# A change to a kernel

A Trainium2 kernel in raw Bass. Each change is traced through the code before it is run; then its result is given, and at the end why.

## The inputs

From the reference program:

~~~python
D_MODEL = 1024
BATCH = 1
SEQ = 256
DEPTH = 2
GRID_W = 64
N_EVEN = (DEPTH + 1) // 2
N_ODD = DEPTH // 2
D_FF = 4 * D_MODEL
NORM_EPS = 1e-6
SSD_HEAD_DIM = 64
SSD_WIDTH = D_MODEL
SSD_HEADS = SSD_WIDTH // SSD_HEAD_DIM
SSD_GROUPS = 2
SSD_STATE = 128
SSD_CONV = 5
SSD_CHUNK = 128
SSD_CONV_CH = SSD_WIDTH + 2 * SSD_GROUPS * SSD_STATE
NA_HEAD_DIM = 64
NA_WIDTH = D_MODEL
NA_HEADS = NA_WIDTH // NA_HEAD_DIM
NA_KH_MAX = 8
NA_KW = 16
AB_IN = SSD_WIDTH + SSD_CONV_CH + 2 * SSD_HEADS + 3 * NA_WIDTH
AB_MIX = SSD_WIDTH + NA_WIDTH
ML_HEADS = 8
ML_DV = 2 * D_MODEL // ML_HEADS
ML_DK = ML_DV // 2
ML_CHUNK = 128
ML_WIDTH = ML_HEADS * ML_DV
ML_QK = ML_HEADS * ML_DK
ML_IN = 2 * ML_QK + 2 * ML_WIDTH + 4 * ML_HEADS
_first_inputs = first_inputs
_narrow_inputs = first_inputs
DEPTH_2 = 1
N_MEM = 256
BRANCH_W = D_MODEL // 2
N_BRANCH = 3
MIX_W = N_BRANCH * BRANCH_W
FOX_HD = 64
FOX_HEADS = BRANCH_W // FOX_HD
FOX_W = FOX_HEADS * FOX_HD
Q_BLOCK = 128
S5_W = BRANCH_W
def setup_inputs(seed=0):
    out = dict(first_inputs(seed))
    for name, value in second_inputs(seed + 1).items():
        if name != "x":
            out[name + "_2"] = value
    return out
def setup_inputs(seed=0):
    import zlib
    import numpy as np
    out = dict(_drawn_inputs(seed))
    spreads = {}
    factors = {'norm_mix_2': 5.436,
     'fox_qnorm_2': 8.0,
     'fox_knorm_2': 8.0,
     's5_a_re_2': 64.0,
     's5_a_im_2': 49.024,
     's5_b_re_2': 64.0,
     's5_b_im_2': 64.0,
     's5_c_re_2': 64.0,
     's5_c_im_2': 64.0,
     's5_log_dt_2': 52.608,
     's5_b_glu_2': 64.0,
     'hg_onorm_2': 8.0,
     'norm_x_2': 8.0,
     'norm_mem_2': 8.0,
     'x_qnorm_2': 8.0,
     'x_knorm_2': 8.0,
     'norm_ffn_2': 16.251}
    for name, (base, spread) in spreads.items():
        noise = np.random.default_rng([zlib.crc32(name.encode()), seed]).standard_normal(out[name].shape)
        drawn = base * np.exp(spread * noise) if base else spread * noise
        out[name] = jnp.asarray(drawn.astype(out[name].dtype))
    for name, factor in factors.items():
        out[name] = (out[name] * factor).astype(out[name].dtype)
    return out
~~~

## The kernel

This version passes the check below. Parts that the changes do not touch are left out, as marked.

~~~python
from contextlib import ExitStack
import numpy as np
import concourse.bass as bass
from concourse import mybir
F32 = mybir.dt.float32
BF16 = mybir.dt.bfloat16
F32R = mybir.dt.float32r
I32 = mybir.dt.int32
ALU = mybir.AluOpType
ACT = mybir.ActivationFunctionType
AX = mybir.AxisListType.X
P = 128
TOK = 256
TT = TOK // P
D = 1024
KD = D // P
CK = 4
CN = 512
HI = 3
# ... lines 20 to 22 left out
RING = 7
# ... lines 24 to 40 left out
PRODUCTS = [
# ... lines 42 to 54 left out
     + groups("tok", 3080, 3592) + groups("tok", 0, 1536) + groups("tok", 3592, 4104)
     + groups("tok", 6152, 7176) + groups("tok", 5128, 6152) + groups("tok", 4104, 5128)),
    ("glu", "s5_w_glu_2", 0, 4, groups("feat", 0, 512)),
    ("hg_out", "w_branch_2", 0, 4, groups("tok", 0, D)),
    ("s5_out", "w_branch_2", 0, 4, groups("tok", 0, D)),
    ("fox_out", "w_branch_2", 0, 4, groups("tok", 0, D)),
    ("mix_out", "w_out_2", 0, KD, groups("tok", 0, D)),
    ("xq", "xq_2", 0, KD, groups("feat", 0, D)),
    ("xo", "xo_2", 0, KD, groups("tok", 0, D)),
    ("gate_up", "w_gate_up_2", 0, KD,
     [("feat", [256 * j, 256 * j + P, FF2T * P + 256 * j, FF2T * P + 256 * j + P]) for j in range(FF2T // 2)]),
# ... lines 66 to 71 stand in the diff
FIRST_PARTS = [(0, 0), (1, 0), (0, 1), (1, 1)]
# ... lines 73 to 75 left out
    at = 0
# ... lines 77 to 86 left out
ORDER = {"in0": [(0, 0), (1, 0), (0, 1), (1, 1)] + [(g, j) for g in range(2, 11) for j in range(2)], "xo": HALVES, "mix_out": HALVES, "xq": HALVES,
         "gate_up": HALVES + [(g, j) for g in range(2, FF2T // 2) for j in range(2)]}
ORDER.update({n: [(0, 0), (0, 1), (1, 0), (1, 1), (0, 2), (1, 2), (0, 3), (1, 3)] for n in ("out0", "out1")})
def stream_of(name):
    _, _, _, kt, grps = next(p for p in PRODUCTS if p[0] == name)
    own = [(kind, i, j, at) for i, (kind, at) in enumerate(grps) for j in range(len(chunks_of(kt)))]
    if name in ORDER:
        own = [next(e for e in own if e[1:3] == place) for place in ORDER[name]]
    if name in NARROW:
        own.insert(2 if name == "in0" else 1, ("narrow", NARROW[name], 0, None))
    after = list(zip(GUESTS.get(name, []), guest_groups(name)))
# ... lines 98 to 102 left out
        for place, (kind, at) in after:
# ... lines 104 to 106 left out
def chunks_of(kt):
    return [(k, min(CK, kt - k)) for k in range(0, kt, CK)]
def pack_stream(inputs):
# ... lines 110 to 112 left out
    for name, weight, layer, kt, grps in PRODUCTS:
        for kind, n, j, cols in stream_of(name):
# ... lines 115 to 121 left out
            k0, nk = chunks_of(KD if kind == "mem" else kt)[j]
# ... lines 123 to 135 left out
def pad_rows(v, at=0):
# ... lines 137 to 156 left out
def pack_masks():
# ... lines 158 to 160 left out
    full, zero = np.full((P, P), none, np.uint16), np.zeros((P, P), np.uint16)
    up, lo = np.where(f >= p, zero, full), np.where(f <= p, zero, full)
# ... lines 163 to 197 left out
    at, where = 0, {}
# ... lines 199 to 209 left out
    for j, at in enumerate((0, 64, 32, 96)):
# ... lines 211 to 223 left out
    at, where = 0, {}
# ... lines 225 to 229 left out
    def __init__(self, sem, before):
        self.sem, self.before = sem, before
    def at(self, n):
        return self.sem, self.before + n
class Steps:
    def __init__(self, eng, sem):
        self.eng, self.sem, self.n = eng, sem, 0
# ... lines 237 to 239 left out
    def wait(self):
        self.eng.wait_ge(self.sem, self.n)
# ... lines 242 to 244 left out
    def __init__(self, tensor):
        self.t, self.at, self.size = tensor, 0, tensor.shape[1]
    def rest(self, n):
        self.at = n
# ... lines 249 to 258 left out
def region(k, at):
    a = Arena(k.arena.t)
# ... lines 261 to 268 stand in the diff
        return self.lo[:, f, at]
class Joined:
    def __init__(self, first, n, second):
        self.first, self.n, self.second = first, n, second
    def made(self, f):
        return self.first.made(f) if f < self.n else self.second.made(f - self.n)
    def hi_tile(self, f, at=slice(None)):
        return self.first.hi_tile(f, at) if f < self.n else self.second.hi_tile(f - self.n, at)
    def lo_tile(self, f, at=slice(None)):
# ... lines 278 to 281 left out
class Core:
    def __init__(self, nc, ctx, params, consts, where_p, where_c):
# ... lines 284 to 291 left out
        self.w_hi = sb("w_hi", [P, HI, CK, CN], F32R)
        sb("high_gap", [P, 16])
        self.h_hi = sb("h_hi", [P, KD, TOK], F32R)
# ... lines 295 to 298 left out
        views, at = {}, start
# ... lines 300 to 305 left out
        self.ring, self.w_lo = views["ring"], views["ring_lo"]
        self.hT, self.h_lo = views["hT"], views["hT_lo"]
# ... lines 308 to 310 left out
        self.hi_done, self.lo_done = self.sem("weights_hi"), self.sem("weights_lo")
# ... lines 312 to 316 left out
        self.cond_loaded = self.sem("cond_loaded")
# ... lines 318 to 323 stand in the diff
        self.sems, self.raised = {}, {}
# ... lines 325 to 328 left out
        self.loaded = [self.sem(f"chunk_loaded{i}") for i in range(RING)]
        self.chunk_used = self.sem("chunk_used")
# ... lines 331 to 337 left out
    def mark(self, name, total):
        if name not in self.sems:
            self.sems[name], self.raised[name] = self.sem(name), 0
# ... lines 341 to 346 stand in the diff
    def con(self, name):
        at, n = self.where_c[name]
        return self.con_all[:, at:at + n]
class Stage:
    def __init__(self, k):
        self.k = k
# ... lines 353 to 382 left out
def rstd(dve, st, var, y, tmp, done=None):
# ... lines 384 to 391 left out
        last = dve.scalar_tensor_tensor(y, tmp, 1.5, y, ALU.add, ALU.mult)
# ... lines 393 to 401 left out
class MemRates(Stage):
    def __init__(self, k, rows, junk, small):
        super().__init__(k)
        self.rows, self.junk, self.small = rows, junk, small
        self.m = {n: k.mark(n, 1) for n in ("row_squares", "mem_rates")}
# ... lines 407 to 409 left out
    def scalar(self, act, st):
# ... lines 411 to 417 left out
        ins.then_inc(self.m["row_squares"].sem, 1)
        yield
        yield
    def vector(self, dve, st):
        s = self.small
        yield
        dve.wait_ge(*self.m["row_squares"].at(1))
# ... lines 425 to 427 left out
class MemTurn(Stage):
    def __init__(self, k, rows, hi, lo, norm, kept):
        super().__init__(k)
        self.rows, self.hi, self.lo, self.norm, self.kept = rows, hi, lo, norm, kept
        self.m = {n: k.mark(n, KD // 2) for n in ("turned_in", "turned_hi", "turned_lo")}
        self.stored = k.mark("mem_high_kept", 16)
    def gpsimd(self, pool, st):
        k = self.k
        pool.wait_ge(*self.norm.m["bank_turned"].at(4))
        pool.wait_ge(k.chunk_used, self.after)
        pool.dma_start(self.rows, k.mem_dram).then_inc(k.mem_in, 16)
        pool.wait_ge(*self.m["turned_hi"].at(KD // 2))
        pool.dma_start(self.kept, self.hi).then_inc(self.stored.sem, 16)
    def tensor(self, pe):
        k, m = self.k, self.m
        pe.wait_ge(k.mem_in, 16)
        pe.wait_ge(*self.norm.m["turned_lo"].at(KD))
# ... lines 445 to 453 left out
    def scalar(self, act, st):
        k, m = self.k, self.m
        for j in range(4):
# ... lines 457 to 460 left out
            ins.then_inc(m["turned_hi"].sem, 1)
            yield
    def vector(self, dve, st):
        k, m = self.k, self.m
        for j in range(4):
            dve.wait_ge(*m["turned_hi"].at(j + 1))
# ... lines 467 to 473 left out
    def __init__(self, k, turn, rates, kept_hi, kept, his, lo, rows):
        self.k, self.turn, self.kept_hi, self.kept, self.his, self.lo, self.rows = k, turn, kept_hi, kept, his, lo, rows
        self.rates = rates
        self.fetched, self.stored = k.mark("mem_high_in", 64), k.mark("mem_kept", 64)
    def fetch(self, pool, g, ready):
        for wait in ready:
# ... lines 480 to 488 left out
class FetchMem(Stage):
    def __init__(self, k, keep, rows):
        super().__init__(k)
        self.keep, self.rows = keep, rows
        self.fetched = [k.mark(f"mem_fetched{i}", 16) for i in range(2)]
    def issue(self, act):
        for n in range(2):
# ... lines 496 to 508 stand in the diff
        k, m = self.k, self.m
        pe.wait_ge(*m["rows_scaled"].at(TT))
        for j in range(4):
            for f in (2 * j, 2 * j + 1):
                for t in range(TT):
                    at = (f % 2) * TOK + t * P
                    last = pe.transpose(k.ps[:, self.bank(f), at:at + P], self.xh[:, t, f * P:(f + 1) * P],
                                        k.con("ident"))
            last.then_inc(m["bank_turned"].sem, 1)
    def squares(self, act):
# ... lines 519 to 522 left out
        ins.then_inc(self.m["row_squares"].sem, 1)
    def scaled(self, act):
        k, m, s = self.k, self.m, self.small
        act.wait_ge(*m["rate_in"].at(1))
        for t in range(TT):
            act.activation(self.xh[:, t, :], k.x[:, t, :], ACT.Identity, scale=s[:, 4 + t:5 + t]) \
               .then_inc(m["rows_scaled"].sem, 1)
    def high(self, act, st, half):
        k, m = self.k, self.m
        act.wait_ge(k.guest_took, 2 * half + 2)
# ... lines 533 to 543 stand in the diff
        st(dve.tensor_scalar(s[:, 2:4], s[:, 0:2], EPS, None, ALU.add))
        rstd(dve, st, s[:, 2:4], s[:, 4:6], s[:, 6:8], self.m["rate_in"])
# ... lines 546 to 553 stand in the diff
        pe.wait_ge(self.k.inputs_in, 48)
# ... lines 555 to 563 left out
class TurnIn(Stage):
    m = {}
    def __init__(self, k, src, nf, hi, lo, scale, ready, bank=4):
        super().__init__(k)
        self.src, self.nf, self.hi, self.lo, self.scale, self.ready, self.bank = src, nf, hi, lo, scale, ready, bank
        marks = {n: k.mark(n, nf // 2) for n in ("turned_in", "turned_hi", "turned_lo")}
        self.m = {**self.m, **marks}
    def made(self, f):
# ... lines 572 to 582 left out
    def take_hi(self, act):
        for j in range(self.nf // 2):
# ... lines 585 to 591 left out
            ins.then_inc(self.m["turned_hi"].sem, 1)
    def take_lo(self, dve):
        for j in range(self.nf // 2):
            dve.wait_ge(*self.m["turned_hi"].at(j + 1))
# ... lines 596 to 610 left out
class TurnHalves(TurnIn):
    def __init__(self, k, src, scale, ready, freed=(), fill=()):
        super().__init__(k, src, KD, k.h_hi, k.h_lo, scale, ready)
        self.freed, self.fill = freed, dict(fill)
    def turn_pair(self, pe, j):
        for wait in self.freed:
            pe.wait_ge(*wait)
        keep_busy(pe, self.k, 4 + j, self.fill.get(j, 0))
        for wait in self.ready(j):
# ... lines 620 to 626 left out
    def hi_pair(self, act, j):
        act.wait_ge(*self.m["turned_in"].at(j + 1))
        bank = self.k.ps[:, 4 + j, :].rearrange("p (a b) -> p a b", a=2)
# ... lines 630 to 634 left out
        ins.then_inc(self.m["turned_hi"].sem, 1)
    def lo_pair(self, dve, j):
        dve.wait_ge(*self.m["turned_hi"].at(j + 1))
        bank = self.k.ps[:, 4 + j, :].rearrange("p (a b) -> p a b", a=2)
# ... lines 639 to 658 left out
class LateNorm(TurnHalves):
    def __init__(self, k, gain, halves, junk, small, rate_row=None, fill=()):
        self.m = {"half_squares": k.mark("half_squares", 2)}
        if rate_row is not None:
            self.m.update({n: k.mark(n, 1) for n in ("rate_in", "rate_laid_out", "rate_row_in")})
        super().__init__(k, k.x, lambda f: gain[:, f:f + 1], lambda j: halves(j // 2), fill=fill)
        self.halves, self.junk, self.small, self.rate_row = halves, junk, small, rate_row
        self.mean = small[:, 4:6]
    def squares(self, act, half):
        at = slice(half * CN, (half + 1) * CN)
        for wait in self.halves(half):
# ... lines 670 to 674 left out
    def tensor(self, pe):
        yield from super().tensor(pe)
        k = self.k
        if self.rate_row is not None:
            pe.wait_ge(*self.m["rate_in"].at(1))
# ... lines 680 to 700 left out
    def vector(self, dve, st):
# ... lines 702 to 710 left out
        if self.rate_row is not None:
            rstd(dve, st, s[:, 4:6], s[:, 8:10], s[:, 10:12])
            dve.tensor_copy(s[:, 6:8], s[:, 8:10]).then_inc(self.m["rate_in"].sem, 1)
# ... lines 714 to 718 left out
class Product(Stage):
    def __init__(self, k, name, src, act_out, dve_out, act_after=None, dve_after=None, is_split=False,
                 guest=None, lead=()):
# ... lines 722 to 724 left out
        self.act_after, self.dve_after = act_after, dve_after
        self.src, self.act_out, self.dve_out, self.guest = src, act_out, dve_out, guest
        _, _, _, self.kt, groups = next(p for p in PRODUCTS if p[0] == name)
        self.kinds = [kind for kind, _ in groups if not is_guest(kind)]
        self.nchunks = len(chunks_of(self.kt))
        self.mem_group, self.mem_chunks = k.groups, []
        if name in MEM_AT:
            k.groups += 1
            k.act_groups.append(k.act_groups[-1] + 1)
# ... lines 734 to 739 stand in the diff
            if is_guest(kind):
                if j == 0:
                    self.guests_after.setdefault(len(self.own) - 1, []).append((k.guests, k.chunks))
# ... lines 743 to 745 left out
            elif kind == "mem":
                self.mem_chunks.append((k.chunks, len(k.split_chunk)))
                k.split_no.append(len(k.split_chunk))
# ... lines 749 to 754 stand in the diff
                k.split_no.append(len(k.split_chunk))
                k.split_chunk.append(k.chunks)
                k.release.append((k.chunk_used, len(k.split_chunk)))
            k.chunks += 1
        k.groups += len(self.kinds)
        k.pieces += 0 if is_split or not self.own or src.made else self.kt // 2
# ... lines 761 to 764 left out
        return 2 * ((self.first_group + i) % 2)
# ... lines 766 to 771 stand in the diff
            pe.wait_ge(k.src_hi, self.first_piece + f // 2 + 1)
            pe.wait_ge(k.src_lo, self.first_piece + f // 2 + 1)
    def tensor(self, pe):
        k, src = self.k, self.src
        for stage in self.lead:
            stage.tensor(pe)
        for e, (c, i, j) in enumerate(self.own):
            if i is None:
                yield from self.narrow(pe, e, c)
                continue
            kind, g, s, bank = self.kinds[i], self.first_group + i, self.first_own + e, self.pair(i)
            if j == 0 and g >= 2:
# ... lines 784 to 798 stand in the diff
                            mm = pe.matmul(k.ps[:, bank + t, :], x_tile(f, slice(t * P, (t + 1) * P)), w,
                                           start=first and n == 0, stop=last and n == 2)
                else:
                    passes = [(src.hi_tile(f), w_hi), (src.lo_tile(f), w_hi), (src.hi_tile(f), w_lo)]
                    for n, (x, w) in enumerate(passes):
                        for q in (0, 2, 1, 3):
                            mm = pe.matmul(k.ps[:, bank + q // 2, (q % 2) * TOK:(q % 2 + 1) * TOK],
                                           w[:, q * P:(q + 1) * P], x,
                                           start=first and n == 0 and q % 2 == 0, stop=last and n == 2,
                                           skip_group_check=True)
                if kk == nk - 1:
                    mm.then_inc(k.chunk_used, 1)
                yield
            for _ in range(CK - nk):
                yield
        if self.end_fill:
            n = self.first_group + len(self.kinds) - 1
# ... lines 816 to 821 stand in the diff
        hi, lo = mem.his[MEM_AT[self.name]], mem.lo
        if j == 0 and kks[0] == 0:
            pe.wait_ge(k.act_took, k.act_groups[self.mem_group - 1])
# ... lines 825 to 836 stand in the diff
                                   start=f == 0 and n == 0, stop=f == KD - 1 and n == 2)
            if kk == CK - 1:
                mm.then_inc(k.chunk_used, 1)
    def mem_on_act(self, act, mem):
        k = self.k
        act.wait_ge(k.chunk_used, self.mem_chunks[1][1] + 1)
# ... lines 843 to 845 left out
    def mem_on_dve(self, dve, mem):
        k = self.k
        dve.wait_ge(k.chunk_used, self.mem_chunks[1][1] + 1)
# ... lines 849 to 851 left out
    def gpsimd(self, pool, st):
        for stage in self.lead:
# ... lines 854 to 867 stand in the diff
                yield
    def narrow_in(self):
        return self.k.chunk_used, self.first_own + [i for _, i, _ in self.own].index(None) + 1
    def split_source(self, eng, j, hi):
        k, (k0, nk) = self.k, chunks_of(self.kt)[j]
        if self.is_split or self.src.made:
            return
        for p in range(k0 // 2, (k0 + nk) // 2):
# ... lines 876 to 878 left out
            else:
                eng.wait_ge(k.src_hi, self.first_piece + p + 1)
                eng.tensor_tensor(self.src.lo[:, at, :], self.src.f[:, at, :], self.src.hi[:, at, :].bitcast(F32),
                                  ALU.subtract).then_inc(k.src_lo, 1)
# ... lines 883 to 901 left out
    def take_on_act(self, act, st, e):
# ... lines 903 to 905 left out
        act.wait_ge(self.k.chunk_used, self.first_own + e + 1)
# ... lines 907 to 909 left out
    def guest_dots(self, dve, n, c, q):
        k = self.k
        c += q // 2
        if q % 2 == 0:
            dve.wait_ge(k.loaded[c % RING], 16 * (c // RING + 1))
# ... lines 915 to 917 left out
    def take_guests(self, dve, st, e):
        k = self.k
        for n, _ in self.guests_after.get(e, []):
            dve.wait_ge(k.guest_dots, 4 * n + 4)
            self.guest.take(dve, st, n).then_inc(k.guest_took, 1)
# ... lines 923 to 953 left out
    def take_on_dve(self, dve, st, e):
# ... lines 955 to 957 left out
        dve.wait_ge(self.k.chunk_used, self.first_own + e + 1)
# ... lines 959 to 962 left out
        bank = self.pair(i) + (self.act_out is not None)
        return self.dve_out(dve, st, i, self.k.ps[:, bank, :])
class FirstProduct(Product):
    def follow(self, norm, cond_in):
        self.norm, self.cond_in = norm, cond_in
# ... lines 968 to 988 left out
    def take_opening(self, dve, st, n):
        dve.wait_ge(self.k.guest_dots, 4 * n + 4)
        self.guest.take(dve, st, n).then_inc(self.k.guest_took, 1)
    def vector(self, dve, st):
# ... lines 993 to 1014 left out
        self.norm.low(dve, 1)
        yield from super().vector(dve, st)
def split_hi(k, act, upto):
    while k.split["act"] < min(upto, len(k.split_chunk)):
# ... lines 1019 to 1038 stand in the diff
        self.stages, self.name = stages, stages[0].name
# ... lines 1040 to 1052 left out
    def __init__(self, k, main, *guests):
        super().__init__(k)
        self.main, self.guests = main, guests
# ... lines 1056 to 1075 left out
    def __init__(self, steps):
        self.steps, self.n = steps, 0
# ... lines 1078 to 1093 left out
    def __init__(self, stage):
        self.stage, self.parts = stage, {}
# ... lines 1096 to 1100 left out
    def __init__(self, k, gain, row, bank, freed=()):
        super().__init__(k)
        self.gain, self.row, self.bank, self.freed = gain, row, bank, freed
        self.m = {n: k.mark(n, c) for n, c in (("gain_laid_out", 1), ("gain_row_in", 2))}
    def lay_out(self, pe):
        for wait in self.freed:
# ... lines 1107 to 1111 left out
    def take(self, act):
        act.wait_ge(*self.m["gain_laid_out"].at(1))
        for n in range(2):
            act.activation(self.row[:, n * CN:(n + 1) * CN], self.k.ps[:, self.bank + n, :], ACT.Identity) \
               .then_inc(self.m["gain_row_in"].sem, 1)
# ... lines 1117 to 1128 left out
    def __init__(self, k, name, src, y, junk, small, guest=None):
        super().__init__(k, name, src, True, True, guest=guest)
        self.before_mem = None
        self.y, self.junk, self.small = y, junk, small
        self.m = {n: k.mark(n, 2) for n in ("post_squares", "post_rows")}
# ... lines 1134 to 1165 left out
        at = slice(i * CN, (i + 1) * CN)
# ... lines 1167 to 1173 left out
class Join(Stage):
    def __init__(self, k, post, scale, shift, rate_row, bank, mem, next_ready=None):
        super().__init__(k)
        self.mem, self.next_ready = mem, next_ready
        self.post, self.scale, self.shift, self.rate_row, self.bank = post, scale, shift, rate_row, bank
        self.m = {n: k.mark(n, c) for n, c in (("post_rate_in", 2), ("x_joined", 4), ("half_squares", 2),
                                               ("rate_in", 2), ("rate_laid_out", 1), ("rate_row_in", 1),
                                               ("bank_turned", 4), ("rows_scaled", KD), ("turned_hi", KD),
                                               ("turned_lo", KD))}
    def made(self, f):
# ... lines 1184 to 1198 left out
        for wait in self.post.taken():
# ... lines 1200 to 1211 left out
    def scalar(self, act, st):
# ... lines 1213 to 1216 left out
        for half in range(2):
# ... lines 1218 to 1230 left out
        for f in range(KD):
            act.wait_ge(*m["rows_scaled"].at(f + 1))
            act.activation(k.h_hi[:, f, :], k.hT[:, f, :], ACT.Identity,
                           bias=self.shift[:, f:f + 1] if self.shift is not None else 0.0).then_inc(m["turned_hi"].sem, 1)
# ... lines 1235 to 1240 left out
        for wait in self.post.taken():
# ... lines 1242 to 1244 left out
        for half in range(2):
# ... lines 1246 to 1266 left out
               .then_inc(m["rows_scaled"].sem, 1)
# ... lines 1268 to 1273 left out
class HiddenSplit(Stage):
    def __init__(self, k, uo, n):
        super().__init__(k)
        self.uo, self.n = uo, n
        self.m = {name: k.mark(name, n) for name in ("hidden_hi", "hidden_lo")}
    def follow(self, up):
        self.first = up.first_group
    def made(self, f):
# ... lines 1282 to 1322 left out
class Conditions:
    def __init__(self, k, mods):
        self.k, self.mods = k, mods
# ... lines 1326 to 1330 left out
        layer, part, half = self.place(n)
        return self.mods[layer][:, part, 4 * half + q:4 * half + q + 1]
    def take(self, dve, st, n):
        k, (layer, part, half) = self.k, self.place(n)
        at = slice(4 * half, 4 * half + 4)
# ... lines 1336 to 1340 left out
        norm = k.par(f"norm{layer}{2 * (part // 3) + (part % 3 == 2)}")[:, at]
# ... lines 1342 to 1356 left out
    def __init__(self, k, src, nf, dst, scale=None):
        super().__init__(k)
        self.src, self.nf, self.dst, self.scale = src, nf, dst, scale
        self.turned = k.mark("bank_turned", nf // 2)
# ... lines 1361 to 1391 left out
    def __init__(self, k, heads, w, q, keys, v, out, buf, table=None, lead=None):
# ... lines 1393 to 1398 left out
        self.small = buf.take(3, TT, 16)
# ... lines 1400 to 1489 left out
    def __init__(self, k, xp):
        super().__init__(k)
        self.xp = xp
# ... lines 1493 to 1495 left out
def waiting(outs, mark):
# ... lines 1497 to 1502 left out
    return tuple(wait_first(out) for out in outs)
def in0_stage(k, xp, xc, zs, qT, kT, v, z_in, guest, norm, mem_stored):
    first = k.groups
    def xbc_act(act, st, i, bank):
        at = 4 * ((i + 2) % 3)
        return act.activation(xp[:, at:at + 2, 2:2 + TOK], bank.rearrange("p (a b) -> p a b", a=2), ACT.Identity)
    def xbc_dve(dve, st, i, bank):
        at = 4 * ((i + 2) % 3)
# ... lines 1511 to 1521 left out
    def act_after(act, st, i):
        if i in (7, 8):
            at = 4 * (i - 7) + 2
            act.wait_ge(k.dve_took, k.dve_groups[first + i + 1])
# ... lines 1526 to 1532 stand in the diff
def softplus_scalar(act, st, k, u, a, wait, done):
# ... lines 1534 to 1536 left out
    st(act.activation(a, a, ACT.Exp, scale=-1.0))
    st.wait()
    act.activation(a, a, ACT.Ln, bias=k.con("ones")[0:a.shape[0], 0:1]).then_inc(done.sem, 1)
class SsdSteps(Stage):
    def __init__(self, k, ssd):
        super().__init__(k)
        self.ssd = ssd
# ... lines 1544 to 1573 left out
    def vector(self, dve, st):
# ... lines 1575 to 1598 left out
        for at in (32, 96):
# ... lines 1600 to 1609 left out
        dve.tensor_tensor(cs, a, cs, ALU.subtract).then_inc(m["offsets_in"].sem, 1)
# ... lines 1611 to 1614 left out
        self.xp, self.xc, self.xt, self.cb, self.cs4, self.bias = xp, xc, xt, cb, cs4, bias
        self.tmp, self.e, self.first, self.narrow_in = tmp, e, in0.first_group, in0.narrow_in()
# ... lines 1617 to 1635 left out
        for half in range(2):
# ... lines 1637 to 1706 left out
        for half in range(2):
# ... lines 1708 to 1761 left out
        def take(p):
            dve.wait_ge(*m["head_out"].at(2 * p + 2))
            dve.scalar_tensor_tensor(self.xc[:, p, :], self.xc[:, p, :], k.par("d_skip")[:, p:p + 1],
                                     k.ps[:, 6, 0:TOK], ALU.mult, ALU.add).then_inc(m["head_taken"].sem, 1)
# ... lines 1766 to 1774 left out
class SsdNorm(Stage):
    def __init__(self, k, xc, zs, zs_r, xc_r, rows, in0, z_in):
        super().__init__(k)
        self.first, self.z_in = in0.first_group, z_in
        self.xc, self.zs, self.zs_r, self.xc_r, self.rows = xc, zs, zs_r, xc_r, rows
        self.m = {n: k.mark(n, c) for n, c in (
            ("gated", 2), ("squared", 2), ("squares_summed", 1), ("squares_taken", 1), ("ssd_scaled", KD), ("mixed_hi", KD), ("mixed_lo", KD))}
    def made(self, f):
# ... lines 1783 to 1838 left out
    def __init__(self, k, table, bias, turn, rates):
        super().__init__(k)
        self.table, self.dram, self.turn, self.rates = table, bias, turn, rates
        self.loaded = [k.mark(f"na_table{i}", 32) for i in range(2)]
# ... lines 1843 to 1853 left out
class Neighbours(Stage):
# ... lines 1855 to 1857 left out
        self.sb, self.pt, self.small, self.hi, self.lo, self.ssd, self.norm = sb, pt, small, hi, lo, ssd, norm
# ... lines 1859 to 1861 left out
        self.loaded = tables.loaded
    def made(self, f):
# ... lines 1864 to 1980 left out
    def __init__(self, k, tmp, negm, acol, floor):
        super().__init__(k)
        self.tmp, self.negm, self.acol, self.floor = tmp, negm, acol, floor
        self.m = {n: k.mark(n, c) for n, c in (("biased", 1), ("log_in", 1), ("sums_in", 1), ("sums_turned", 1),
                                               ("gates_split", 2), ("gates_in", 2),
                                               ("negated", 1), ("gates_hi", 1))}
# ... lines 1987 to 2016 left out
        ig, fg, ln, lf, b, a, mm = (tmp[0:64, j, :] for j in range(7))
# ... lines 2018 to 2043 left out
        for at in (0, 32):
# ... lines 2045 to 2048 left out
class Mlstm(Stage):
# ... lines 2050 to 2052 left out
        self.h, self.e, self.sc, self.small, self.junk = h, e, sc, small, junk
        self.hi, self.lo, self.first, self.o_in = hi, lo, first, o_in
# ... lines 2055 to 2062 left out
    def made(self, f):
        return [self.m["mixed_hi"].at(f + 1), self.m["mixed_lo"].at(f + 1)]
    def hi_tile(self, f, at=slice(None)):
        return self.hi[f // 4 % 2][:, f // 8 * 4 + f % 4, at]
    def lo_tile(self, f, at=slice(None)):
# ... lines 2068 to 2127 left out
        for kind, i in self.steps:
# ... lines 2129 to 2141 left out
        for kind, i in self.steps:
# ... lines 2143 to 2208 left out
        for kind, i in self.steps:
# ... lines 2210 to 2243 left out
    at = ar.at
# ... lines 2245 to 2254 left out
    hi = [k.arena_lo[:, at_q + n * 8 * TOK:at_q + (n + 1) * 8 * TOK].rearrange("p (f c) -> p f c", c=TOK)
          for n in range(2)]
# ... lines 2257 to 2320 left out
    def __init__(self, k, y, heads, w, factor, sq, small, extra=None):
        super().__init__(k)
        self.y, self.heads, self.w, self.factor, self.extra = y, heads, w, factor, extra
        self.sq, self.small = sq, small
# ... lines 2325 to 2347 left out
    def __init__(self, k, tmp, negc, in2):
        super().__init__(k)
        self.tmp, self.negc, self.narrow_in = tmp, negc, in2.narrow_in()
        self.m = {n: k.mark(n, 1) for n in ("forget_biased", "forget_log_in", "forget_summed")}
# ... lines 2352 to 2376 left out
    def __init__(self, k, v, bb, spread, bT, mag, turns):
        super().__init__(k)
        self.v, self.bb, self.spread, self.bT, self.mag, self.turns = v, bb, spread, bT, mag, turns
        self.m = {"phase": k.mark("s5_phase", 2), "exp": k.mark("s5_exp", 2), "sin": k.mark("s5_sin", 2),
                  "spread": k.mark("s5_spread", 4), "turned": k.mark("s5_turned", 2), "taken": k.mark("s5_taken", 2)}
# ... lines 2382 to 2636 left out
    def __init__(self, k, f, key, b, tmp, first):
        super().__init__(k)
        self.f, self.key, self.b, self.tmp, self.first = f, key, b, tmp, first
        self.m = {n: k.mark(n, c) for n, c in (("hg_log_in", 1), ("hg_summed", 2 * HGH), ("hg_key_in", 1))}
# ... lines 2641 to 2814 left out
    def __init__(self, k, qk, sq, small, qkT, in2, hgrn):
        super().__init__(k)
        self.qk, self.sq, self.small, self.qkT, self.first, self.hgrn = qk, sq, small, qkT, in2, hgrn
        self.m = {n: k.mark(n, c) for n, c in (("qk_squares", TT), ("fox_rates", 1), ("qk_scaled", TT),
                                               ("fox_turned", 4), ("fox_qk", 4))}
# ... lines 2820 to 2876 left out
class Fox(Stage):
    def __init__(self, k, qkT, negc, v, sb, pt, small, hi, lo, in2, prep, gate, hg_norm):
        super().__init__(k)
        self.qkT, self.negc, self.v, self.sb, self.pt, self.small = qkT, negc, v, sb, pt, small
        self.hi, self.lo, self.first, self.prep, self.gate, self.hg_norm = hi, lo, in2, prep, gate, hg_norm
        self.m = {n: k.mark(n, FOXH) for n in ("scores_in", "maxima_in", "probs_in", "shares_in", "probs_turned",
                                               "probs_taken", "heads_out")}
        self.m.update({n: k.mark(n, FOXH // 2) for n in ("heads_hi", "heads_lo")})
# ... lines 2885 to 2941 left out
    def scalar(self, act, st):
        k, m, s = self.k, self.m, self.small
        for h in range(FOXH + 4):
# ... lines 2945 to 2954 left out
            if h < FOXH:
# ... lines 2956 to 2958 left out
                for t in range(TT):
                    last = act.activation(self.sb[:, h % 3, t, :], k.ps[:, 4 + h % 2, t * TOK:(t + 1) * TOK], ACT.Exp,
                                          bias=s[:, 0, t, h:h + 1], accum_out=s[:, 1, t, h:h + 1])
# ... lines 2962 to 2989 left out
def in2_stage(k, fqk, fv, suT, hqT, fT, hi, hg, gl, join):
# ... lines 2991 to 2999 left out
    def act_after(act, st, i):
# ... lines 3001 to 3006 left out
    outs = by_ranges((1, to_features(suT)), (1, to_features(fT)), (1, (q_act, q_dve)), (1, to_rows(hi)),
# ... lines 3008 to 3010 left out
class Gates(Stage):
    ORDER = (2, 1, 0)
    def __init__(self, k, gl, first):
        super().__init__(k)
        self.gl, self.first, self.opened = gl, first, k.mark("gates_opened", 3)
# ... lines 3016 to 3032 left out
    def __init__(self, k, name, src, take, lead=()):
        super().__init__(k, name, src, None, None, lead=lead)
        self.take = take
# ... lines 3036 to 3039 left out
    def take(dve, st, i, banks):
        at = slice(i * CN, (i + 1) * CN)
        return dve.tensor_tensor(k.x[:, :, at], k.x[:, :, at], banks, ALU.add)
# ... lines 3043 to 3054 left out
class SwiGlu(Stage):
    def __init__(self, k, uo, side, rate_row, norm):
        super().__init__(k)
        self.uo, self.side, self.rate_row, self.norm = uo, side, rate_row, norm
        self.n = FF2T // 2
        self.m = {n: k.mark(n, self.n) for n in ("swi_silu", "gated_product", "hidden_hi", "hidden_lo")}
    def made(self, f):
# ... lines 3062 to 3099 left out
class HgNorm(Stage):
    def __init__(self, k, o, gate, junk, small, hi, lo, hgrn):
        super().__init__(k)
        self.o, self.gate, self.junk, self.small, self.hi, self.lo = o, gate, junk, small, hi, lo
        self.hgrn = hgrn
        self.m = {n: k.mark(n, c) for n, c in (("head_squares", 1), ("head_gated", 1), ("heads_turned", 2),
                                               ("mixed_hi", 2), ("mixed_lo", 2))}
    def made(self, f):
# ... lines 3108 to 3159 left out
class GluIn(Stage):
    def __init__(self, k, z, zo, s5):
        super().__init__(k)
        self.z, self.zo, self.s5 = z, zo, s5
        self.m = {n: k.mark(n, 1) for n in ("glu_hi", "glu_lo")}
    def made(self, f):
# ... lines 3166 to 3176 left out
class GluTail(Stage):
    def __init__(self, k, gate, z, z_hi, z_lo, hi, lo, glu_in):
        super().__init__(k)
        self.gate, self.z, self.z_hi, self.z_lo, self.hi, self.lo, self.glu_in = gate, z, z_hi, z_lo, hi, lo, glu_in
        self.m = {n: k.mark(n, 1) for n in ("glu_whole", "gated_product", "glu_hi", "glu_lo")}
    def made(self, f):
# ... lines 3183 to 3206 left out
    def __init__(self, k, rows, junk, small, kT, fetch, hg_norm):
        super().__init__(k)
        self.rows, self.junk, self.small, self.kT, self.fetch, self.hg_norm = rows, junk, small, kT, fetch, hg_norm
        self.m = {n: k.mark(n, c) for n, c in (("qk_squares", 1), ("qk_scaled", 1), ("bank_turned", 4), ("key_in", 4))}
# ... lines 3211 to 3276 left out
class CrossAttention(Stage):
# ... lines 3278 to 3287 left out
    def made(self, f):
# ... lines 3289 to 3368 left out
    def scalar(self, act, st):
        k, m, s = self.k, self.m, self.small
        def probs(h):
# ... lines 3372 to 3374 left out
            for t in range(TT):
                ins = act.activation(self.sb[:, h % 2, t, :], k.ps[:, 4 + h % 2, t * TOK:(t + 1) * TOK], ACT.Exp,
                                     bias=s[:, 0, t, h:h + 1], scale=s[:, 1, t, h:h + 1], accum_out=s[:, 2, t, h:h + 1])
# ... lines 3378 to 3445 left out
def block2_stages(k, base, small, keep, s5, post):
# ... lines 3447 to 3509 left out
    def glu_act(act, st, i, bank):
        for f in range(2):
            ins = act.activation(s5T[:, f, :], bank[:, f * TOK:(f + 1) * TOK], ACT.Sigmoid,
                                 bias=k.par("s5_b_glu")[:, f:f + 1])
# ... lines 3514 to 3583 left out
def all_stages(k, bias, kept, kept_hi):
    ar = k.arena
    small, mods = ar.take(1, 96)[:, 0, :], [ar.take(6, KD) for _ in range(2)]
    base = ar.at
    stages = []
    ring2 = lambda at, a, b, lo=False: (k.arena_lo if lo else k.arena.t)[:, at:at + a * b] \
# ... lines 3590 to 3597 left out
    at_c = ar.at
# ... lines 3599 to 3607 left out
    at_t = ar.at
# ... lines 3609 to 3613 left out
    xh = region(k, at_c).take(TT, D)
# ... lines 3615 to 3618 left out
    nb = region(k, at_d)
    na_hi = ring2(nb.at, KD, TOK, True)
    nb.take(KD, TOK)
    na_pt = nb.take(2, TT, TOK)
    assert nb.at <= at_t
# ... lines 3624 to 3630 stand in the diff
    mem_rates = MemRates(k, mem_rows, region(k, SPARE).take(TT, D), k.fox_small[:, 0:8])
    at_m = base + 2 * 32 * TOK + 2 * TT * D
    mem_his = [ring2(at, KD, TOK, True) for at in (at_m, at_m, base + 8 * D, at_m)]
    mem = MemGroups(k, mem_turn, mem_rates, kept_hi, kept, mem_his, mem_lo, region(k, at_m).take(TT, CN))
    tables = BiasLoad(k, table, bias, mem_turn, mem_rates)
# ... lines 3636 to 3638 left out
    norm = SsdNorm(k, xc[:, 0:KD, :], zs, ring2(at_z, KD, TOK, True), ring2(at_x, KD, TOK, True), rows, in0, z_in)
# ... lines 3640 to 3780 left out
~~~

## The check

Each version is built for the chip and then run in the instruction-level simulator with its race detector on. The run must end, and the outputs must be finite and agree with the reference within bounds. A version can fail by a data race, a semaphore race, a deadlock, NaN or inf, wrong values, a read of memory that it has not written, or a refusal by the build. The simulator fills memory that was never written with NaN and refuses most reads of bytes that still belong to an earlier tile. The race detector takes semaphore waits and drains, with what follows from them, as order. Queue order serves between TensorE's matmuls and transposes, except in the row-tile case below; on another engine it does not order a compute instruction's write after an earlier compute instruction's read, whatever the distance. It also counts as data races, when nothing orders them, two engines on one PSUM bank and 32-partition quadrant, reads included; two matmuls from different row tiles of one tiling mode into one bank and quadrant; and two Pool instructions in which different Q7 cores both read or both write the same 16 partitions, the cores being counted from each operand's start partition. A wait on an engine's compute instruction covers its earlier compute instructions. Most reads of SBUF or PSUM bytes last written under another tensor's name are refused, padding included.

## Change 1, to the kernel above

~~~diff
--- before.py
+++ after.py
@@ -66,6 +66,7 @@
     ("swi_down", "w_down_2", 0, FF2T, groups("tok", 0, D)),
 ]
 MEM_AT = {"up0": 0, "in1": 1, "up1": 2, "in2": 3}
+PLAIN = {"in0": (0, 1, 2)}
 GUESTS = {"in0": [-1, -1, 0, 1, 10, 12, 14, 16, 18], "out0": [5],
           "up0": [1, 3, 5, 7, 9, 11], "down0": [1, 4, 7, 10, 13],
           "out1": [3], "up1": [3, 9]}
@@ -261,8 +262,8 @@
     a.rest(at)
     return a
 class Operand:
-    def __init__(self, f, hi, lo, made=None):
-        self.f, self.hi, self.lo, self.made = f, hi, lo, made
+    def __init__(self, f, hi, lo, made=None, full=None, full_made=None):
+        self.f, self.hi, self.lo, self.made, self.full, self.full_made = f, hi, lo, made, full, full_made
     def hi_tile(self, f, at=slice(None)):
         return self.hi[:, f, at]
     def lo_tile(self, f, at=slice(None)):
@@ -318,6 +319,7 @@
         self.release = []
         self.split_no = []
         self.split_chunk = []
+        self.plain = set()
         self.narrow_splits = set()
         self.ps = ctx.enter_context(nc.psum_tensor("ps", [P, 8, 512], F32))
         self.where_p, self.where_c = where_p, where_c
@@ -341,6 +343,10 @@
         m = Mark(self.sems[name], self.raised[name])
         self.raised[name] += total
         return m
+    def rank(self, s):
+        return s - sum(1 for p in self.plain if p < s)
+    def split_at(self, r):
+        return next(s for s in range(len(self.split_chunk)) if s not in self.plain and self.rank(s) == r)
     def par(self, name):
         at, n = self.where_p[name]
         return self.par_all[:, at:at + n]
@@ -496,13 +502,15 @@
             act.wait_ge(*self.keep.kept_at(3))
             act.dma_start(self.rows[n], self.keep.kept[n]).then_inc(self.fetched[n].sem, 16)
 class FirstNorm(Stage):
-    def __init__(self, k, scale, shift, xh, small):
+    def __init__(self, k, scale, shift, xh, small, full):
         super().__init__(k)
-        self.scale, self.shift, self.xh, self.small = scale, shift, xh, small
-        self.m = {n: k.mark(n, c) for n, c in (("row_squares", 1), ("rate_in", 1), ("rows_scaled", TT),
+        self.scale, self.shift, self.xh, self.small, self.full = scale, shift, xh, small, full
+        self.m = {n: k.mark(n, c) for n, c in (("row_squares", 1), ("turned_full", KD), ("rate_in", 1), ("rows_scaled", TT),
                                                ("bank_turned", 4), ("turned_hi", KD), ("turned_lo", KD))}
     def made(self, f):
         return [self.m["turned_hi"].at(f + 1), self.m["turned_lo"].at(f + 1)]
+    def full_made(self, f):
+        return [self.m["turned_full"].at(f + 1)]
     def bank(self, f):
         return 4 + f // 2
     def turn(self, pe):
@@ -533,11 +541,11 @@
         for f in range(4 * half, 4 * half + 4):
             act.wait_ge(*m["bank_turned"].at(f // 2 + 1))
             src = k.ps[:, self.bank(f), (f % 2) * TOK:(f % 2 + 1) * TOK]
-            st(act.activation(k.hT[:, f, :], src, ACT.Identity, scale=self.scale[:, f:f + 1],
-                              bias=self.shift[:, f:f + 1]))
-            st.wait()
-            act.activation(k.h_hi[:, f, :], src, ACT.Identity, scale=self.scale[:, f:f + 1],
-                           bias=self.shift[:, f:f + 1]).then_inc(m["turned_hi"].sem, 1)
+            act.activation(self.full[:, f, :], src, ACT.Identity, scale=self.scale[:, f:f + 1],
+                           bias=self.shift[:, f:f + 1]).then_inc(m["turned_full"].sem, 1)
+        for f in range(4 * half, 4 * half + 4):
+            act.wait_ge(*m["turned_full"].at(f + 1))
+            act.activation(k.h_hi[:, f, :], self.full[:, f, :], ACT.Identity).then_inc(m["turned_hi"].sem, 1)
     def rate(self, dve, st):
         s = self.small
         dve.wait_ge(*self.m["row_squares"].at(1))
@@ -546,8 +554,9 @@
     def low(self, dve, half):
         k, m = self.k, self.m
         for f in range(4 * half, 4 * half + 4):
+            dve.wait_ge(*m["turned_full"].at(f + 1))
             dve.wait_ge(*m["turned_hi"].at(f + 1))
-            dve.tensor_tensor(k.h_lo[:, f, :], k.hT[:, f, :], k.h_hi[:, f, :].bitcast(F32), ALU.subtract) \
+            dve.tensor_tensor(k.h_lo[:, f, :], self.full[:, f, :], k.h_hi[:, f, :].bitcast(F32), ALU.subtract) \
                .then_inc(m["turned_lo"].sem, 1)
 class Inputs(Stage):
     def tensor(self, pe):
@@ -734,6 +743,7 @@
             k.dve_groups.append(k.dve_groups[-1] + 1)
         self.first_group, self.first_own = k.groups, len(k.split_chunk) + (2 if name in MEM_AT else 0)
         self.first_guest = k.guests
+        self.waited = set()
         self.first_piece = k.pieces
         self.own, self.guests_after = [], {}
         for kind, i, j, _ in stream_of(name):
@@ -749,6 +759,8 @@
                 k.split_chunk.append(k.chunks)
                 k.release.append((k.chunk_used, len(k.split_chunk)))
             else:
+                if len(self.own) in PLAIN.get(name, ()):
+                    k.plain.add(len(k.split_chunk))
                 self.own.append((k.chunks, None if kind == "narrow" else i, j))
                 if kind == "narrow":
                     k.narrow_splits.add(len(k.split_chunk))
@@ -766,6 +778,9 @@
     def wait_source(self, pe, f):
         k = self.k
         if self.src.made:
+            if f in self.waited:
+                return
+            self.waited.add(f)
             for wait in self.src.made(f):
                 pe.wait_ge(*wait)
         elif f % 2 == 0 and not self.is_split:
@@ -784,15 +799,19 @@
                 if k.act_groups[g - 1]:
                     pe.wait_ge(k.act_took, k.act_groups[g - 1])
                 pe.wait_ge(k.dve_took, k.dve_groups[g - 1])
-            pe.wait_ge(k.hi_done, s + 1)
-            pe.wait_ge(k.lo_done, s + 1)
+            if s in k.plain:
+                yield from self.plain_chunk(pe, c, i, j, kind, bank)
+                continue
+            r = k.rank(s)
+            pe.wait_ge(k.hi_done, r + 1)
+            pe.wait_ge(k.lo_done, r + 1)
             k0, nk = chunks_of(self.kt)[j]
             for kk in range(nk):
                 f = k0 + kk
-                if i == 0:
+                if i == 0 or self.name in PLAIN:
                     self.wait_source(pe, f)
                 first, last = f == 0, f == self.kt - 1
-                w_hi, w_lo = k.w_hi[:, s % HI, kk, :], k.w_lo[:, c % RING, kk, :]
+                w_hi, w_lo = k.w_hi[:, r % HI, kk, :], k.w_lo[:, c % RING, kk, :]
                 if kind == "tok":
                     for n, (x_tile, w) in enumerate([(src.hi_tile, w_hi), (src.lo_tile, w_hi), (src.hi_tile, w_lo)]):
                         for t in range(TT):
@@ -816,6 +835,25 @@
             pe.wait_ge(k.act_took, k.act_groups[n])
             pe.wait_ge(k.dve_took, k.dve_groups[n])
             keep_busy(pe, k, self.pair(len(self.kinds) - 2), self.end_fill)
+    def plain_chunk(self, pe, c, i, j, kind, bank):
+        k, src = self.k, self.src
+        pe.wait_ge(k.loaded[c % RING], 16 * (c // RING + 1))
+        k0, nk = chunks_of(self.kt)[j]
+        for kk in range(nk):
+            f = k0 + kk
+            for wait in src.full_made(f):
+                pe.wait_ge(*wait)
+            first, last, w = f == 0, f == self.kt - 1, k.ring[:, c % RING, kk, :]
+            if kind == "tok":
+                for t in range(TT):
+                    mm = pe.matmul(k.ps[:, bank + t, :], src.full[:, f, t * P:(t + 1) * P], w, start=first, stop=last)
+            else:
+                for q in (0, 2, 1, 3):
+                    mm = pe.matmul(k.ps[:, bank + q // 2, (q % 2) * TOK:(q % 2 + 1) * TOK], w[:, q * P:(q + 1) * P],
+                                   src.full[:, f, :], start=first and q % 2 == 0, stop=last, skip_group_check=True)
+            if kk == nk - 1:
+                mm.then_inc(k.chunk_used, 1)
+            yield
     def mem_part(self, pe, mem, j, kks):
         k, (c, s) = self.k, self.mem_chunks[j]
         bank = 2 * (self.mem_group % 2)
@@ -825,12 +863,13 @@
             pe.wait_ge(k.dve_took, k.dve_groups[self.mem_group - 1])
             pe.wait_ge(*mem.fetched.at(16 * (MEM_AT[self.name] + 1)))
             pe.wait_ge(*mem.turn.m["turned_lo"].at(KD // 2))
+        r = k.rank(s)
         if kks[0] == 0:
-            pe.wait_ge(k.hi_done, s + 1)
-            pe.wait_ge(k.lo_done, s + 1)
+            pe.wait_ge(k.hi_done, r + 1)
+            pe.wait_ge(k.lo_done, r + 1)
         for kk in kks:
             f = CK * j + kk
-            w_hi, w_lo = k.w_hi[:, s % HI, kk, :], k.w_lo[:, c % RING, kk, :]
+            w_hi, w_lo = k.w_hi[:, r % HI, kk, :], k.w_lo[:, c % RING, kk, :]
             for n, (x, w) in enumerate([(hi, w_hi), (lo, w_hi), (hi, w_lo)]):
                 for t in range(TT):
                     mm = pe.matmul(k.ps[:, bank + t, :], x[:, f, t * P:(t + 1) * P], w,
@@ -854,14 +893,30 @@
             stage.gpsimd(pool, st)
     def narrow(self, pe, e, c):
         k, src, s = self.k, self.src, self.first_own + e
-        pe.wait_ge(k.hi_done, s + 1)
-        pe.wait_ge(k.lo_done, s + 1)
+        if s in k.plain:
+            yield from self.plain_narrow(pe, c)
+            return
+        r = k.rank(s)
+        pe.wait_ge(k.hi_done, r + 1)
+        pe.wait_ge(k.lo_done, r + 1)
         for f in range(KD):
             self.wait_source(pe, f)
             at = slice((f % 4) * P, (f % 4 + 1) * P)
-            w_hi, w_lo = k.w_hi[:, s % HI, f // 4, at], k.w_lo[:, c % RING, f // 4, at]
+            w_hi, w_lo = k.w_hi[:, r % HI, f // 4, at], k.w_lo[:, c % RING, f // 4, at]
             for n, (x, w) in enumerate([(src.hi_tile(f), w_hi), (src.lo_tile(f), w_hi), (src.hi_tile(f), w_lo)]):
                 mm = pe.matmul(k.ps[:, 4, 0:TOK], w, x, start=f == 0 and n == 0, stop=f == KD - 1 and n == 2)
+            if f == KD - 1:
+                mm.then_inc(k.chunk_used, 1)
+            if f % 2:
+                yield
+    def plain_narrow(self, pe, c):
+        k, src = self.k, self.src
+        pe.wait_ge(k.loaded[c % RING], 16 * (c // RING + 1))
+        for f in range(KD):
+            for wait in src.full_made(f):
+                pe.wait_ge(*wait)
+            mm = pe.matmul(k.ps[:, 4, 0:TOK], k.ring[:, c % RING, f // 4, (f % 4) * P:(f % 4 + 1) * P],
+                           src.full[:, f, :], start=f == 0, stop=f == KD - 1)
             if f == KD - 1:
                 mm.then_inc(k.chunk_used, 1)
             if f % 2:
@@ -1019,20 +1074,26 @@
         s = k.split["act"]
         c = k.split_chunk[s]
         k.split["act"] += 1
+        if s in k.plain:
+            continue
+        r = k.rank(s)
         act.wait_ge(k.loaded[c % RING], 16 * (c // RING + 1))
-        if s >= HI:
-            act.wait_ge(k.chunk_used, s - HI + 1)
+        if r >= HI:
+            act.wait_ge(k.chunk_used, k.split_at(r - HI) + 1)
         n = 2 if s in k.narrow_splits else CK
-        act.activation(k.w_hi[:, s % HI, 0:n, :], k.ring[:, c % RING, 0:n, :], ACT.Identity).then_inc(k.hi_done, 1)
+        act.activation(k.w_hi[:, r % HI, 0:n, :], k.ring[:, c % RING, 0:n, :], ACT.Identity).then_inc(k.hi_done, 1)
 def split_lo(k, dve, upto):
     while k.split["dve"] < min(upto, len(k.split_chunk)):
         s = k.split["dve"]
         c = k.split_chunk[s]
         k.split["dve"] += 1
-        dve.wait_ge(k.hi_done, s + 1)
+        if s in k.plain:
+            continue
+        r = k.rank(s)
+        dve.wait_ge(k.hi_done, r + 1)
         n = 2 if s in k.narrow_splits else CK
         dve.tensor_tensor(k.w_lo[:, c % RING, 0:n, :], k.ring[:, c % RING, 0:n, :],
-                          k.w_hi[:, s % HI, 0:n, :].bitcast(F32), ALU.subtract).then_inc(k.lo_done, 1)
+                          k.w_hi[:, r % HI, 0:n, :].bitcast(F32), ALU.subtract).then_inc(k.lo_done, 1)
 class Chain(Stage):
     def __init__(self, k, *stages):
         super().__init__(k)
@@ -1526,7 +1587,7 @@
             act.activation(zs[:, at:at + 2, :], zs[:, at:at + 2, :], ACT.Silu).then_inc(z_in.sem, 1)
     outs = by_ranges((3, (xbc_act, xbc_dve)), (2, (q_act, q_dve)), (2, to_features(kT)),
                      (2, waiting((z_act, z_dve), mem_stored)), (2, to_rows(v)))
-    in0 = FirstProduct(k, "in0", Operand(None, k.h_hi, k.h_lo, norm.made), *outs, act_after, None, guest=guest,
+    in0 = FirstProduct(k, "in0", Operand(None, k.h_hi, k.h_lo, norm.made, norm.full, norm.full_made), *outs, act_after, None, guest=guest,
                        lead=(Pads(k, xp),))
     in0.follow(norm, k.mark("cond_in", 1))
     return in0
@@ -3624,7 +3685,8 @@
     y, junk = region(k, at_c).take(TT, D), region(k, at_c + TT * D).take(2, CN)
     gain_row = region(k, at_c + 3 * D).take(1, D)[:, 0, :]
     z_in = k.mark("z_gate_in", 2)
-    first_norm = FirstNorm(k, mods[0][:, 1, :], mods[0][:, 0, :], region(k, at_t).take(TT, D), small[:, 8:16])
+    first_norm = FirstNorm(k, mods[0][:, 1, :], mods[0][:, 0, :], region(k, at_t).take(TT, D), small[:, 8:16],
+                           ring2(at_c + 2 * KD * TOK, KD, TOK))
     mem_rows = region(k, at_t).take(TT, D)
     mem_lo = ring2(SPARE, KD, TOK, True)
     mem_turn = MemTurn(k, mem_rows, ring2(at_z, KD, TOK, True), mem_lo, first_norm, kept_hi)
~~~

### Trace

1. Hunks in order.
- `PLAIN = {"in0": (0, 1, 2)}`: a set of own-chunk indices.
- `Operand` gains `full` and `full_made`.
- `k.plain`, `rank`, `split_at`: renumbering of split chunks.
- `FirstNorm`: new buffer `full`, new semaphore `turned_full` (KD), banks 4 to 7.
- `high` and `low`: `k.hT` is replaced by `full`.
- `Product.__init__`: `waited`, and marking of plain chunks.
- `wait_source`: skips an f already waited for.
- `tensor`: plain branch, r in place of s for `hi_done`, `lo_done` and the `w_hi` slot.
- `plain_chunk`, `plain_narrow`: matmuls from `k.ring` and `src.full`.
- `mem_part`, `narrow`, `split_hi`, `split_lo`: rank in place of s.
- `in0_stage` passes `norm.full`; `all_stages` places it at `at_c + 2 * KD * TOK`.

2. Which chunks are plain? `ORDER["in0"]` starts (0,0), (1,0), (0,1), (1,1), and `own.insert(2 ...)` puts the narrow chunk third. `len(self.own)` is read before the append, and guests do not append to `own`. The plain chunks are therefore (0,0), (1,0) and the narrow one. If `in0` is the first product they are s = 0, 1, 2. Marking happens at construction, in the else branch before `split_chunk` grows, so the set holds the right s.

3. Do ranks agree across engines? For s = 3, `rank` gives 0; s = 4 gives 1; s = 6 gives 3. ACT increments `hi_done` once per non-plain chunk, and DVE waits `r + 1` and increments `lo_done` once. PE waits `r + 1` on both. For s = 3 that is 1, 1, 1, the same events as before. `mem_part` and `narrow` use the same rank, so the streams stay aligned to the last chunk.

4. Can a `w_hi` slot be overwritten while PE reads it? For r = 3, s = 6, slot 0: ACT waits `chunk_used` for `split_at(0) + 1` = 4. Chunk s = 3 was the earlier user of slot 0 and raises `chunk_used` to 4. Plain chunks still increment `chunk_used` on their last matmul, so the count remains s + 1. In the middle, s = 20 has r = 17 and waits 18 = s - 2, exactly the old value. Only s = 3, 4, 5 lose a wait, and they are the first users of their slots. Closed by the `split_at(r - HI) + 1` line.

5. Is the ring slot safe for a plain chunk? PE waits `loaded[c % RING]` for `16 * (c // RING + 1)`, and the DMA skill page says the full increment means all data has landed. No ACT or DVE instruction splits that slot now. `release` names `chunk_used`, raised by PE at completion, so the next DMA follows the read. `w_lo` is not written for it, and the read goes under the name `ring`, the name the DMA filled. The narrow chunk reads `f // 4` = 0 and 1 only, matching its two-block split length.

6. Are the new operands legal? `k.ring` is subtracted against `w_hi.bitcast(F32)` and the `lo=False` form of `ring2` takes `k.arena.t`, so both plain operands look like F32. The moving side is 512 columns for "tok" and 256 for "feat", within one bank. Plain chunks f = 0 to 3 start the group, and the F32R chunks f = 4 to 7 continue it with `first` false. For "feat", q = 0 and q = 2 each start a different bank; q = 1 and q = 3 then overwrite cleared bits, as the PSUM skill page describes. Bank totals add correctly.

7. Does every reader of `full` wait? ACT writes `full[:, f, :]` and raises `turned_full`; the second ACT loop waits f + 1 before making `h_hi`. DVE waits both `turned_full` and `turned_hi`. PE waits `full_made(f)`, which is `at(f + 1)`. The removed `st.wait()` guarded the old write to `k.hT`, and the new wait takes over that duty. The low part is `full` minus its rounding, so the sum is preserved.

8. Does `plain_narrow` collide with ACT on bank 4? It writes `k.ps[:, 4, 0:TOK]` at f = 0 with a start that clears the bank's `has_written` bits, while f = 0 and f = 1 of the transposed input lie in bank 4. Its own first wait covers only `turned_full` 1, with f = 1 still to be read. However, (0,0) and (1,0) came first on PE and waited through f = 3, value 4, so both reads of bank 4 are complete. `h_hi` now comes from `full`, not PSUM, so no later read returns there. Closed by the earlier `full_made` waits on PE.

9. Are `h_hi` and `h_lo` ready for non-plain chunks? With the old condition `i == 0`, chunk (1,1) and later ones relied on group 0. Now (0,1) waits f = 4 to 7; `turned_lo` 8 also covers f = 0 to 3, being increments of one DVE in order. `i == 0 or self.name in PLAIN` makes (2,0) wait on f = 0 to 3 explicitly. `waited` skips only waits PE has already passed. Other products keep their first wait for each f.

10. Could a cycle appear? Chunk (0,0) needs half 0 of `high`, which needs `guest_took` 2. The narrow chunk needs half 1 and `guest_took` 4, as before. Every wait on `hi_done` names its old event, ACT's slot waits are equal or weaker, and PE's source waits for plain chunks are earlier events. The ACT and DVE orders inside `FirstProduct` are in left-out lines, but the printed changes mostly remove or preserve dependencies; among the additions, DVE's `turned_full` is already implied by `turned_hi`.

11. Who else owns `full`'s bytes? It spans `at_c + 4096` to `at_c + 6144`. `y`, `junk` and `gain_row` end at `at_c + 4096`, just touching it. `FirstNorm.xh` and `mem_rows` start at `at_t`; whether `at_t` is at least `at_c + 6144`, and where `xp` with its pads lies, is set in left-out lines. An overlap with `xh` would race with later transposes. For outputs of `in0`, a first take comes after (0,1), which waited `turned_lo` 8, so PE, ACT and DVE reads of `full` precede it. A writer released by `narrow_in` alone would lack that order, since the narrow chunk no longer waits on `turned_lo`; its buffers are not printed either.

12. Weighing: counters, slots, banks and precision all close. The riskiest new access is ACT's write to `full` in the shared arena; its readers are closed by `turned_full`, its later product writers by (0,1)'s `turned_lo` wait, while its neighbours are unseen. No printed line shows an overlap. The forecast is a pass, with a data race over the arena bytes as the leading alternative.

Verdict before the run: it passes the check (chance of passing: 73 in 100).

### Result

The version passed the check.

## Why change 1 passed

A near version failed with a data race:

~~~text
PsumBankConflict: PSUM bank conflict (core 0): PE WRITE(ps) and the earlier Activation READ(ps) both use PSUM bank 4, partitions 0-31, and nothing orders them: the earlier instruction is Activation instruction #11 and engine PE is only synchronized with Activation instructions through #9.
Prior Instruction I-10391 : ACT Activation out=[dt.float32r@h_hi_set+256:[[2048, 128], [1, 256]]] in=[dt.float32@ps_set+2304:[[4096, 128], [1, 256]], dt.float32@arena_at_53_set+97:[[25984, 128], [1, 1]], dt.float32@arena_at_53_set+105:[[25984, 128], [1, 1]], 0] func=ActivationFunctionType.Identity  update:S[turned_hi]++1
[cut]
~~~

From that version to this one:

~~~diff
--- before.py
+++ after.py
@@ -545,7 +545,6 @@
                            bias=self.shift[:, f:f + 1]).then_inc(m["turned_full"].sem, 1)
         for f in range(4 * half, 4 * half + 4):
-            src = k.ps[:, self.bank(f), (f % 2) * TOK:(f % 2 + 1) * TOK]
-            act.activation(k.h_hi[:, f, :], src, ACT.Identity, scale=self.scale[:, f:f + 1],
-                           bias=self.shift[:, f:f + 1]).then_inc(m["turned_hi"].sem, 1)
+            act.wait_ge(*m["turned_full"].at(f + 1))
+            act.activation(k.h_hi[:, f, :], self.full[:, f, :], ACT.Identity).then_inc(m["turned_hi"].sem, 1)
     def rate(self, dve, st):
         s = self.small
~~~

The break that the message reports is in PSUM bank 4. `bank(f)` is `4 + f // 2`, so transposed pairs f = 0 and 1 sit there, and `plain_narrow` writes `k.ps[:, 4, 0:TOK]`. PE waits only on `turned_full`, having passed f = 3 in plain chunks (0,0) and (1,0). That orders the first loop of `high`, whose reads of bank 4 raise `turned_full`. It says nothing of the second loop, which raises `turned_hi`.

The near version's second loop read `src` from PSUM again. Its message shows ACT reading `ps_set+2304` into `h_hi_set+256`: 2304 = 4 × 512 + 256, so bank 4, f = 1, updating `turned_hi`. PE was synchronized only through Activation #9, the read was #11. The PE writer is not named; likely it is `plain_narrow`.

Here the line `act.activation(k.h_hi[:, f, :], self.full[:, f, :], ACT.Identity)` reads SBUF, and its `turned_full` wait orders the same-engine write. So the last PSUM reads are those that PE waits for.

In the earlier kernel chunk (0,0), ahead of `narrow`, called `wait_source` for f = 0 to 3, which waits on `turned_hi` and `turned_lo`, so PE had covered both reads of bank 4; the first wait of `narrow` itself covered only f = 0. The rule, two engines on one bank and quadrant need an order, reads included, stands in the PSUM skill page and the message.

The trace in hindsight. The forecast was right. Step 8 decided it: PE had waited through value 4, and "`h_hi` now comes from `full`, not PSUM, so no later read returns there", which is exactly the difference from the near version. Recounted: s = 20 gives r = 17 and a wait of 18; `full` spans `at_c + 4096` to `at_c + 6144`. Step 11 rested on left-out lines for `at_t`, `xp` and the buffers released by `narrow_in`; step 10 also left the order inside `FirstProduct` unseen. The pass settles those arena and deadlock doubts for the simulator only; the chip was not run. Step 6's F32 reading of the arena agrees with the `dt.float32` operands in the message.

To carry over. When a matmul's wait is moved to an earlier semaphore, list every other engine's access to the PSUM bank it overwrites, reads included, and check that each one is still ordered before the matmul, by that wait or an earlier one of PE, including a second read of the same source for another output.
